# A change to a kernel

A Trainium2 kernel in raw Bass. Each change is traced through the code before it is run; then its result is given, and at the end why.

## The inputs

From the reference program:

~~~python
D_MODEL = 1024
BATCH = 1
SEQ = 256
DEPTH = 2
CTX_LEN = 256
GRID_W = 64
MLA_HEADS = 8
QK_NOPE_DIM = 64
QK_ROPE_DIM = 32
QK_HEAD_DIM = QK_NOPE_DIM + QK_ROPE_DIM
V_HEAD_DIM = 64
Q_LORA_RANK = 256
KV_LORA_RANK = 128
MLA_OUT = MLA_HEADS * V_HEAD_DIM
CONV_DIM = 512
CONV_K = 3
IN_SPLITS = [Q_LORA_RANK,
             Q_LORA_RANK + KV_LORA_RANK,
             Q_LORA_RANK + KV_LORA_RANK + QK_ROPE_DIM,
             Q_LORA_RANK + KV_LORA_RANK + QK_ROPE_DIM + CONV_DIM,
             Q_LORA_RANK + KV_LORA_RANK + QK_ROPE_DIM + 2 * CONV_DIM]
D_IN = Q_LORA_RANK + KV_LORA_RANK + QK_ROPE_DIM + 3 * CONV_DIM
KV_COL_START = Q_LORA_RANK
KV_COL_END = Q_LORA_RANK + KV_LORA_RANK + QK_ROPE_DIM
MIX_WIDTH = MLA_OUT + CONV_DIM
D_FF = 2816
N_MOD = 9
ROPE_BASE = 10000.0
EPS = 1e-6
Q_BLOCK = 128
ATTN_SCALE = 1.0 / math.sqrt(QK_HEAD_DIM)
DEPTH_2 = 1
D_MIX = D_MODEL
ML_HEADS = 4
ML_HEAD_DIM = 128
ML_WIDTH = ML_HEADS * ML_HEAD_DIM
HG_HEADS = 4
CONV_W = 3
def setup_inputs(seed=0):
    out = dict(first_inputs(seed))
    for name, value in second_inputs(seed + 1).items():
        if name != "x":
            out[name + "_2"] = value
    return out
def setup_inputs(seed=0):
    import zlib
    import numpy as np
    out = dict(_drawn_inputs(seed))
    spreads = {}
    factors = {'ctx': 3.245,
     'b_ada': 3.037,
     'q_norm_w': 8.0,
     'kv_norm_w': 8.0,
     'norm1_w_2': 2.976,
     'mlstm_norm_w_2': 14.704,
     'hgrn_lb_logits_2': 8.0,
     'hgrn_norm_w_2': 3.113,
     'norm2_w_2': 6.541}
    for name, (base, spread) in spreads.items():
        noise = np.random.default_rng([zlib.crc32(name.encode()), seed]).standard_normal(out[name].shape)
        drawn = base * np.exp(spread * noise) if base else spread * noise
        out[name] = __import__('jax').numpy.asarray(drawn.astype(out[name].dtype))
    for name, factor in factors.items():
        out[name] = (out[name] * factor).astype(out[name].dtype)
    return out
~~~

## The kernel

This version passes the check below. Parts that the changes do not touch are left out, as marked.

~~~python
from contextlib import ExitStack
import numpy as np
import concourse.bass as bass
from concourse import mybir
F32 = mybir.dt.float32
F32R = mybir.dt.float32r
U32 = mybir.dt.uint32
ACT = mybir.ActivationFunctionType
ALU = mybir.AluOpType
AX_X = mybir.AxisListType.X
P = 128
D = 1024
KC = D // P
CTX, LAT = 256, 256
T = CTX + LAT
FF = 2816
FC = FF // P
DEPTH = 2
N_MOD, N_MOD_2 = 9, 6
HEADS, NOPE, ROPE, VD = 8, 64, 32, 64
# ... lines 21 to 25 left out
EPS = 1e-6
SCALE = QK ** -0.5
UNIT = 2 * P
# ... lines 29 to 31 left out
N_SCALED = 3
MH = 4
MSCALE = P ** -0.5
# ... lines 35 to 49 left out
EARLY_CONSTS = 3 * P + 32 + 2 * LAT + 1
CONSTS, N_CONSTS = _columns(
# ... lines 52 to 54 left out
GROUPS = (KC, KC, FC - 2 * KC)
SIDES = {"ada0": N_MOD * D // UNIT, "ada1": N_MOD * D // UNIT, "mod": N_MOD_2 * D // UNIT}
# ... lines 57 to 60 left out
COLUMNS = [(name, j) for name, n in SIDES.items() for j in range(n * UNIT // P)
           if (name, j * P // UNIT) not in SIDE_UNITS]
# ... lines 63 to 68 left out
def sums_before(n):
    return sum(conditions(column) for column in COLUMNS[:n])
# ... lines 71 to 73 left out
    for name, first in (("10", 3), ("20", 2), ("11", 2)):
# ... lines 75 to 98 left out
AT = {unit: at for at, unit in enumerate(ORDER)}
# ... lines 100 to 120 left out
def build_program(nc, stream, sides_in, columns_in, cond_in, x_in, ctx2_in, params_in, consts_in, out, until=None):
    with ExitStack() as stack:
        def sb(name, shape):
            return stack.enter_context(nc.sbuf_tensor(name, shape, F32))
        raw = [sb(f"raw{s}", [P, KC, UNIT]) for s in range(RING)]
        x = sb("x", [P, KC, T])
        squares = sb("squares", [P, 4, T])
# ... lines 128 to 130 left out
        late = sb("late", [P, max(N_CONSTS - EARLY_CONSTS, 2 * D)])
        cond_rows = late[:, 0:2 * D].rearrange("p (c k) -> p c k", c=2)
        column_slots = sb("columns_raw", [P, COLUMN_RING, D])
        columns_raw = [column_slots[:, s, :] for s in range(COLUMN_RING)]
        cond = sb("cond", [P, KC, CENTRE + 32])
        mods = [sb(f"mod_{name}", [P, n * UNIT // P, 2]) for name, n in SIDES.items()]
# ... lines 137 to 143 stand in the diff
        shift_strip = sb("shift_strip", [P, KC, 34])
        w_hi = stack.enter_context(nc.sbuf_tensor("w_hi", [P, 2, KC, P], F32R))
        w_lo = stack.enter_context(nc.sbuf_tensor("w_lo", [P, 2, KC, P], F32R))
        with ExitStack() as shared:
            h_hi = shared.enter_context(nc.sbuf_tensor("h_hi", [P, KC, T], F32R))
            h_lo = shared.enter_context(nc.sbuf_tensor("h_lo", [P, KC, T], F32R))
# ... lines 150 to 153 left out
        bank = [stack.enter_context(nc.psum_tensor(f"bank{b}", [P, 512], F32)) for b in range(8)]
        sems = {}
        def sem(name):
            if name not in sems:
                sems[name] = stack.enter_context(nc.semaphore(name))
            return sems[name]
        def param(name, a=0, n=None):
            first, width = PARAMS[name]
            return params[:, first + a:first + a + (width - a if n is None else n)]
        def const(name, a=0, n=None, rows=P):
            first, width = CONSTS[name]
            held, first = (consts, first) if first < EARLY_CONSTS else (late, first - EARLY_CONSTS)
            return held[0:rows, first + a:first + a + (width - a if n is None else n)]
        ident, ones = const("ident"), const("ones")
# ... lines 168 to 173 left out
        column_done = sem("column_done")
# ... lines 175 to 179 left out
        x_updated = sem("x_updated")
        UPDATES = [f"{s}{i}" for i in range(DEPTH) for s in ("ffn1", "mix", "ffn2")]
        BANKED = UPDATES + ["mix_b", "ffn_b"]
        NORMS = [(f"norm{n + 1}{i}", 3 * i + n, CTX if i == DEPTH - 1 and n == 2 else 0)
# ... lines 184 to 186 left out
        NORM_AT = {name: n for n, (name, _, _) in enumerate(NORMS)}
        UPDATED = {name: updates for name, updates, _ in NORMS}
        START = {name: t0 for name, _, t0 in NORMS}
# ... lines 190 to 192 left out
        TURNED_BANK = (6, 7, 0, 1)
        SUM_BANK, SPREAD_BANK = 4, 5
        norm_rms, norm_rinv = small[:, 64:68], small[:, 68:72]
        ADDED = KC - 2
        square_sum = rinv
        norm_diag = rms
        def earlier(name, counts):
            return sum(1 for n, (other, _, t0) in enumerate(NORMS) if n < NORM_AT[name] and counts(other, t0))
        def modulated(name, t0):
            return not name.startswith("final")
# ... lines 203 to 209 stand in the diff
            return bank[6 if name == "norm10" else SUM_BANK]
        def raw_parts(name, kc=KC):
            return (1 if START[name] else 2) * kc + sum((1 if START[other] else 2) * KC for other in DELAYED[:DELAYED.index(name)])
# ... lines 213 to 216 left out
        areas = [((lambda kc: h_hi[:, kc, :]), (lambda kc: h_lo[:, kc, :])),
                 ((lambda kc: hidden_hi[:, TAIL + kc, :]), (lambda kc: hidden_lo[:, TAIL + kc, :]))]
        OPERAND_AREA = {"norm10": 1, "norm20": 0, "norm30": 0, "norm11": 1, "norm21": 0, "norm31": 0, "norm_a": 0}
        RAW_AREA = {"norm10": 0, "norm20": 1, "norm30": 1, "norm11": 0, "norm21": 1, "norm31": 1}
# ... lines 221 to 226 left out
        unit_bias = small[:, 76:84].rearrange("p (s c) -> p s c", s=2)
        delayed_bias = [[[unit_bias[:, sub, 2 * u + which:2 * u + which + 1] for which in range(2)] for sub in range(2)]
# ... lines 229 to 238 stand in the diff
            return KC * (UPDATES.index(update) if update in UPDATES else 3 * DEPTH + 1 + BANKED.index(update) - 3 * DEPTH)
        IN_BANK = (0, 1, 2, 3) + (6, 7, 2, 3) * 3
# ... lines 241 to 244 left out
        class Chain:
            def __init__(self, engine, name):
                self.engine, self.sem, self.n = engine, sem(name), 0
            def mark(self, instruction):
                self.n += 1
                instruction.then_inc(self.sem, 1)
                return self.n
            def wait(self, n):
                self.engine.wait_ge(self.sem, n)
            def link(self, instruction):
                self.wait(self.mark(instruction))
# ... lines 256 to 314 left out
        gate_h = column_slots.rearrange("p s (k t) -> p (s k) t", t=LAT)
# ... lines 316 to 323 left out
        border_squares = [arena[:, kc, 0:CTX] for kc in range(KC)]
        ctx_h = [arena[:, KC + kc, 0:CTX] for kc in range(KC)]
        ctx_rms, ctx_rinv, rms_row = arena[:, 2 * KC, 0:CTX], arena[:, 2 * KC + 1, 0:CTX], arena[0:1, 2 * KC + 2, 0:CTX]
# ... lines 327 to 343 left out
        def modulation(name, kc, which):
            if name in ("norm_a", "norm_b"):
                mod, j = mods[2], ("norm_a", "norm_b").index(name)
            else:
                mod, j = mods[int(name[5])], int(name[4]) - 1
            shift = KC * 3 * j + kc
            return scales[:, kc, which:which + 1], mod[:, shift, which:which + 1]
# ... lines 351 to 391 left out
        def _(pe):
# ... lines 393 to 399 left out
                    pe.wait_ge(sem("rms_ready"), At.norms)
# ... lines 401 to 467 left out
                pe.wait_ge(sem("square_added"), adds_before(name) + adds(name))
# ... lines 469 to 471 left out
                last.then_inc(sem("norm_summed"), 1)
                At.norms = n + 1
            def spread_scale(name):
                pe.wait_ge(sem("rinv_ready"), DELAYED.index(name) + 1)
                for tc in range((T - START[name]) // P):
                    last = nc.tensor.matmul(sum_bank(name)[:, tc * P:(tc + 1) * P], norm_rinv[:, tc:tc + 1].broadcast_to([P, P]),
                                            ident, start=True, stop=True, skip_group_check=True)
                last.then_inc(sem("rinv_spread"), 1)
                At.delayed = DELAYED.index(name) + 1
            def raw_unit(name, unit, accs, start, marks, at):
                n, t0, k = NORM_AT[name], START[name], DELAYED.index(name)
                hi, lo = normed(start, RAW_AREA[name])
# ... lines 484 to 521 left out
            def bias_sums(k, at):
# ... lines 523 to 525 left out
                for u in range(RAW_UNITS):
                    full_wait(pe, at + u)
                    for kc in range(KC):
                        g = 32 * (kc % 4)
                        last = nc.tensor.matmul(bank[BIAS_BANK][g:g + 32, 0:UNIT], shift_strip[:, kc, 2 - 2 * u:34 - 2 * u],
                                                raw[(at + u) % RING][:, kc, :],
                                                start=u == 0 and kc < 4, stop=u == 1 and kc >= 4, skip_group_check=True)
# ... lines 533 to 555 stand in the diff
                n, t0 = NORM_AT[name], START[name]
                pe.wait_ge(sem("side_done"), At.turned)
                for k, part in enumerate((square_sum, squares[:, 2, :], squares[:, 3, :])):
                    if k == 0:
                        pe.wait_ge(sem("square_added"), adds_before(name) + adds(name))
                    else:
                        pe.wait_ge(sem("square_ready"), KC * n + ADDED + k)
# ... lines 563 to 567 left out
                last.then_inc(sem("norm_summed"), 1)
                At.norms = n + 1
                pe.wait_ge(sem("diag_ready"), diags_before(name) + (T - t0) // P)
                nc.tensor.matmul(bank[SPREAD_BANK][:, 0:T - t0], ones, norm_diag[:, 0:T - t0], start=True, stop=True)\
                    .then_inc(sem("rinv_spread"), 1)
            def swiglu(name, norm, norm_after):
                f, t0 = FFNS.index(name), START[norm]
                operand = normed(t0, OPERAND_AREA[norm])
                def pair(p):
# ... lines 577 to 585 left out
                    if p == 0:
                        _, last = joint_product(accs, [operand] * 2, await_chunk)
# ... lines 588 to 597 left out
            def down(name, update, hidden_before, t0, norm_after):
                before = KC * BANKED.index(update)
                operand = (lambda kc: hidden_parts(name, kc)[0][:, t0:]), (lambda kc: hidden_parts(name, kc)[1][:, t0:])
                for j in range(4 * len(GROUPS)):
                    at = AT[f"down{name}", j]
                    g, pair_of_chunks = j % len(GROUPS), j // len(GROUPS)
                    full_wait(pe, at)
                    if name == "21" and j == CTX_SUM:
                        pe.wait_ge(sem("ctx_added"), KC - 1)
                        nc.tensor.matmul(bank[SUM_BANK][:, 0:CTX], ones, border_squares[0], start=True, stop=True)\
                            .then_inc(sem("ctx_summed"), 1)
# ... lines 609 to 621 stand in the diff
                    full_wait(pe, AT[name, j])
                    if j == 0 and await_chunk:
# ... lines 624 to 626 left out
                    if j == 3:
                        pe.wait_ge(x_updated, before_updates(update) + 2)
# ... lines 629 to 746 left out
            def projections():
                def await_chunk(part, kc):
                    pe.wait_ge(sem(part), h_before("norm_a") + kc + 1)
                full_wait(pe, AT["gate", 0])
                full_wait(pe, AT["in", 0])
                pe.wait_ge(sem("ctx_ready"), KC)
# ... lines 753 to 758 stand in the diff
                    if m >= 1:
                        pe.wait_ge(sem("value_moved"), m)
                    for c in range(4):
                        last = nc.tensor.transpose(bank[4][:, c * P:(c + 1) * P], squares[:, m % 2, c * P:(c + 1) * P], ident)
# ... lines 763 to 775 left out
            def hgrn():
# ... lines 777 to 809 left out
                def ctx_product(hd):
                    for d in range(2):
                        for c in range(2):
                            last = nc.tensor.matmul(bank[hd][:, c * LAT:(c + 1) * LAT], hg_ctx_keys[d][:, hd, c * P:(c + 1) * P],
                                                    hg_queries[d][:, hd, :], start=d == 0 and c == 0, stop=d == 1,
                                                    skip_group_check=True)
# ... lines 816 to 838 left out
            def mlstm():
                pe.wait_ge(sem("late_consts"), 16)
# ... lines 841 to 845 left out
                        last = nc.tensor.matmul(bank[2][:, at:at + MH], u_rows[d][:, c * P:(c + 1) * P], const("ident", 0, MH, rows=MH),
                                                start=True, stop=True)
                    for b in range(2):
                        at = 2 * 4 * MH + MH * (2 * d + b)
                        last = nc.tensor.matmul(bank[2][:, at:at + MH], floor_rows[d][:, b * P:(b + 1) * P], const("ident", 0, MH, rows=MH),
                                                start=True, stop=True)
# ... lines 852 to 876 left out
                for n in range(2 * MH):
# ... lines 878 to 885 left out
                    for b in range(2):
                        chunks = [c for c in range(4) if c < 2 or lat_valid(d, c - 2)[0] <= b * P < lat_valid(d, c - 2)[1]]
# ... lines 888 to 897 left out
            def conv_ffn():
# ... lines 899 to 905 left out
                                pe.wait_ge(sem("h_ready"), h_before("norm_b") + kc + 1)
# ... lines 907 to 911 left out
                pe.sem_inc(sem("up_moved"), 3)
# ... lines 913 to 916 left out
            pe.sem_inc(sem("pair_moved"), 3)
# ... lines 918 to 922 left out
            for i in range(DEPTH):
                swiglu(f"1{i}", f"norm1{i}", f"norm2{i}")
# ... lines 925 to 931 stand in the diff
                out_product("out", "mix_b", CTX, "norm_b",
                            lambda part, kc: pe.wait_ge(sem("mixed_b" if part == "h_ready" else "out_high"), kc + 1))
                conv_ffn()
        @block.scalar
        def _(act):
# ... lines 937 to 939 left out
            def convert(at, sub, chunks=KC):
                buffer = At.half % 2
                full_wait(act, at)
                if At.half:
                    act.wait_ge(half_begun, At.half)
                nc.scalar.activation(w_hi[:, buffer, 0:chunks, :], raw[at % RING][:, 0:chunks, sub * P:(sub + 1) * P], ACT.Copy)\
                    .then_inc(half_high, 1)
                At.half += 1
            def side(b):
# ... lines 949 to 951 left out
                nc.scalar.activation(side_row[:, :], bank[ROW_BANK][:, 0:UNIT], ACT.Copy).then_inc(sem("side_row"), 1)
            def cond_silu(b):
                act.wait_ge(loaded, 32 + 16 * (b + 1))
                nc.scalar.activation(late[:, 0:2 * D], late[:, 0:2 * D], ACT.Silu).then_inc(sem("cond_rows"), 1)
            def square(name, kc):
# ... lines 957 to 967 stand in the diff
                    act.wait_ge(sem("ctx2_loaded"), 16)
                for kc in range(2 * (n - CTX_SQUARES), 2 * (n - CTX_SQUARES) + 2):
                    if 0 <= kc < KC:
                        nc.scalar.activation(border_squares[kc], x[:, kc, 0:CTX], ACT.Square).then_inc(sem("ctx_squared"), 1)
# ... lines 972 to 976 left out
                if 0 <= kc < KC:
# ... lines 978 to 980 left out
                    nc.scalar.activation(h_hi[:, kc, 0:CTX], ctx_h[kc], ACT.Copy).then_inc(sem("ctx_high"), 1)
# ... lines 982 to 989 left out
            def delayed_norm(name, first, second, third):
# ... lines 991 to 1003 left out
                act.wait_ge(sem("norm_summed"), n + 1)
                nc.scalar.activation(norm_rms[:, 0:(T - t0) // P], sum_bank(name)[:, 0:(T - t0) // P], ACT.Sqrt, bias=const("eps"),
                                     scale=1.0 / D).then_inc(sem("rms_ready"), 1)
                if k:
                    convert(second, 0)
                act.wait_ge(sem("rinv_spread"), n + 1)
# ... lines 1010 to 1013 left out
                for kc in range(KC + 1):
# ... lines 1015 to 1017 left out
                    if kc == 5:
                        act.wait_ge(sem("bias_sum"), k + 1)
                        nc.scalar.activation(side_row[:, :], bank[BIAS_BANK][:, 0:UNIT], ACT.Copy).then_inc(sem("bias_row"), 1)
                convert(third, 0)
            def modulate(name, kc):
                hi = areas[OPERAND_AREA[name]][0]
                t0 = START[name]
                if t0 == 0 and kc < KC:
                    act.wait_ge(sem("h_scaled"), h_before(name) + kc + 1)
                    s, b = modulation(name, kc, 1)
                    own.mark(nc.scalar.activation(scaled[:, kc % N_SCALED, 0:CTX], scaled[:, kc % N_SCALED, 0:CTX], ACT.Identity, bias=b, scale=s))
                if kc > 0:
                    act.wait_ge(sem("h_lat_ready"), h_before(name) + kc)
                    own.wait(own.n - (1 if kc < KC and t0 == 0 else 0))
                    nc.scalar.activation(hi(kc - 1)[:, t0:], scaled[:, (kc - 1) % N_SCALED, t0:], ACT.Copy).then_inc(sem("h_high"), 1)
            def norm(name, squared=0, then=None):
                n, t0 = NORM_AT[name], START[name]
# ... lines 1035 to 1045 stand in the diff
                    return
                for kc in range(KC + 1):
                    if t0 == 0 and kc < KC:
                        act.wait_ge(sem("h_scaled"), h_before(name) + kc + 1)
                        s, b = modulation(name, kc, 1)
                        own.mark(nc.scalar.activation(squares[:, kc % 4, 0:CTX], squares[:, kc % 4, 0:CTX], ACT.Identity, bias=b, scale=s))
                    if kc > 0:
                        act.wait_ge(sem("h_lat_ready"), h_before(name) + kc)
# ... lines 1054 to 1059 stand in the diff
                    act.wait_ge(sem("pair_ready"), p + (UP * f + 1))
                    nc.scalar.activation(squares[:, j, t0:], bank[PAIR_BANKS[j][0]][:, 0:T - t0], ACT.Silu).then_inc(sem("silu_ready"), 1)
                def delayed_silu(p=0):
# ... lines 1063 to 1068 left out
                def high(p, j):
                    act.wait_ge(sem("pair_moved"), p + (UP * f + 4))
                    nc.scalar.activation(hidden_parts(name, p)[0][:, t0:], squares[:, j, t0:], ACT.Copy).then_inc(sem("hidden_high"), 1)
# ... lines 1072 to 1161 left out
                    act.wait_ge(sem("h_ready"), h_before(f"norm2{i}") + KC)
# ... lines 1163 to 1189 left out
                nc.scalar.activation(gate_tmp[0], gate_tmp[0], ACT.Ln, bias=const("ones", 0, 1)).then_inc(sem("gate_log"), 1)
# ... lines 1191 to 1280 left out
                nc.scalar.activation(hg_sums, hg_sums, ACT.Sqrt, bias=const("eps"), scale=1.0 / P).then_inc(sem("hg_rms"), 1)
# ... lines 1282 to 1310 left out
                nc.scalar.activation(ml_sums, ml_sums, ACT.Sqrt, bias=const("eps"), scale=1.0 / P).then_inc(sem("ml_rms"), 1)
# ... lines 1312 to 1337 left out
            def conv_ffn():
# ... lines 1339 to 1348 left out
                def gate(p, j):
# ... lines 1350 to 1375 left out
            nc.scalar.activation(small[:, 72:73], const("eps"), ACT.Sqrt)
            side(0)
            for i in range(DEPTH):
# ... lines 1379 to 1390 stand in the diff
                norm("norm_b", ADDED)
                conv_ffn()
                norm("final2", ADDED)
        @block.vector
        def _(dve):
# ... lines 1396 to 1398 left out
            def convert(at, sub, chunks=KC):
                buffer = At.half % 2
                dve.wait_ge(half_high, At.half + 1)
                nc.vector.tensor_tensor(w_lo[:, buffer, 0:chunks, :], raw[at % RING][:, 0:chunks, sub * P:(sub + 1) * P],
                                        w_hi[:, buffer, 0:chunks, :].bitcast(F32), ALU.subtract).then_inc(half_ready, 1)
                At.half += 1
            def side(b):
# ... lines 1406 to 1409 left out
                bias = param("b_ada0", 2 * j, 2 * n).rearrange("p (n q) -> p n q", q=2).unsqueeze(3).broadcast_to([P, n, 2, 2])
# ... lines 1411 to 1418 left out
            def column(n):
# ... lines 1420 to 1422 left out
                bias = param("b_mod" if name == "mod" else f"b_{name}", j, 1)
# ... lines 1424 to 1452 left out
            def raw_low(name, kc):
                for k, (which, a, b) in enumerate(halves(name)):
                    hi, lo = (part(kc)[:, a:b] for part in areas[RAW_AREA[name]])
# ... lines 1456 to 1460 left out
                dve.wait_ge(sem("square_ready"), KC * n + kc + 1)
                dve.wait_ge(sem("square_added"), adds_before(name) + kc - 1)
                nc.vector.tensor_tensor(square_sum[:, t0:], square_sum[:, t0:], squares[:, kc % 4, t0:], ALU.add).then_inc(sem("square_added"), 1)
            def delayed_norm(name, first, second, third):
# ... lines 1465 to 1473 left out
                dve.wait_ge(sem("rms_ready"), n + 1)
# ... lines 1475 to 1480 left out
                hi, lo = areas[OPERAND_AREA[name]]
                before = h_before(name)
                for kc in range(KC + 2):
                    if kc < KC:
                        if kc >= N_SCALED:
                            dve.wait_ge(sem("h_ready"), before + kc - N_SCALED + 1)
                        nc.vector.tensor_tensor(scaled[:, kc % N_SCALED, t0:], x[:, kc, t0:], norm_scale[:, t0:], ALU.mult)\
                            .then_inc(sem("h_scaled"), 1)
                    if 1 <= kc <= KC:
                        dve.wait_ge(sem("h_scaled"), before + kc)
                        s, b = modulation(name, kc - 1, 0)
                        target = scaled[:, (kc - 1) % N_SCALED, CTX:]
                        nc.vector.tensor_scalar(target, target, s, b, ALU.mult, ALU.add).then_inc(sem("h_lat_ready"), 1)
                    if kc >= 2:
                        c = kc - 2
                        dve.wait_ge(sem("h_high"), before + c + 1)
                        nc.vector.tensor_tensor(lo(c)[:, t0:], scaled[:, c % N_SCALED, t0:], hi(c)[:, t0:].bitcast(F32), ALU.subtract)\
                            .then_inc(sem("h_ready"), 1)
# ... lines 1499 to 1502 left out
                nc.vector.tensor_copy(small[:, 76:84], bank[BIAS_BANK][:, UNIT:UNIT + 8]).then_inc(sem("bias_moved"), 1)
            def gate_factors(which, j, factor):
                first = KC * (3 * j + 2)
                modulated_by(which, first, KC)
                own.link(nc.vector.tensor_scalar(gates[:, :, :], mods[which][:, first:first + KC, :], factor, None, ALU.mult))
# ... lines 1508 to 1520 stand in the diff
                    convert(*then)
                dve.wait_ge(sem("rinv_spread"), n + 1)
                factor = bank[SPREAD_BANK][:, 0:T - t0]
                if name.startswith("final"):
                    for kc in range(KC):
                        nc.vector.scalar_tensor_tensor(x[:, kc, t0:], x[:, kc, t0:], param(name, kc, 1), factor,
                                                       ALU.mult, ALU.mult).then_inc(x_updated, 1)
                    return
                split = name != "norm_b"
                before = h_before(name)
                marks = []
                for kc in range(KC + 2):
                    if kc < KC:
                        target = gate_h[:, kc, :] if split else h[:, kc, t0:]
                        nc.vector.tensor_tensor(target, x[:, kc, t0:], factor, ALU.mult).then_inc(sem("h_scaled"), 1)
                    if 1 <= kc <= KC:
                        dve.wait_ge(sem("h_scaled"), before + kc)
                        s, b = modulation(name, kc - 1, 0)
                        target = gate_h[:, kc - 1, :] if split else h[:, kc - 1, CTX:]
                        nc.vector.tensor_scalar(target, target, s, b, ALU.mult, ALU.add)\
                            .then_inc(sem("h_lat_ready" if split else "h_ready"), 1)
                    if split and kc >= 2:
                        c = kc - 2
                        dve.wait_ge(sem("h_high"), before + c + 1)
                        dve.wait_ge(sem("h_lat_ready"), before + c + 1)
# ... lines 1546 to 1551 stand in the diff
                    dve.wait_ge(sem("silu_ready"), p + (UP * f + 1))
                    nc.vector.tensor_tensor(squares[:, j, t0:], squares[:, j, t0:], bank[PAIR_BANKS[j][1]][:, 0:T - t0], ALU.mult)\
# ... lines 1554 to 1559 left out
                def delayed_product(p=0):
                    dve.wait_ge(sem("bias_moved"), DELAYED.index(norm_name) + 1)
# ... lines 1562 to 1568 left out
                def rest(p, j):
                    dve.wait_ge(sem("hidden_high"), p + (UP * f + 1))
                    hi, lo = hidden_parts(name, p)
# ... lines 1572 to 1599 left out
            def update_chunk(name, kc, t0):
                dve.wait_ge(sem("acc_ready"), KC * BANKED.index(name) + kc + 1)
                acc = bank[OUT_BANK[kc]]
                for start, which in ((0, 1), (CTX, 0)):
                    if start >= t0:
                        last = nc.vector.scalar_tensor_tensor(x[:, kc, start:start + CTX], acc[:, start - t0:start - t0 + CTX],
                                                              gates[:, kc, which:which + 1], x[:, kc, start:start + CTX],
                                                              ALU.mult, ALU.add)
                last.then_inc(x_updated, 1)
# ... lines 1609 to 1614 stand in the diff
                    kc = n - CTX_SCALED
                    nc.vector.tensor_tensor(ctx_h[kc], x[:, kc, 0:CTX], ctx_rinv, ALU.mult).then_inc(sem("ctx_scaled"), 1)
                if 0 <= n - CTX_LOW < KC:
# ... lines 1618 to 1621 left out
            def down(name, update, t0, which, j_gate, factor, norm_after, ahead=()):
                delayed = norm_after in DELAYED
                for n in range(2 * 4 * len(GROUPS)):
# ... lines 1625 to 1628 left out
                    if n < len(ahead):
                        ahead[n]()
                    if name == "21":
# ... lines 1632 to 1637 stand in the diff
                    if done >= 0 and done // 2 % len(GROUPS) == len(GROUPS) - 1:
                        update_chunk(update, 2 * (done // 2 // len(GROUPS)) + done % 2, t0)
# ... lines 1640 to 1666 left out
            def mla_and_conv(i):
                tag, t0 = f"mix{i}", CTX if i == DEPTH - 1 else 0
                def delayed_latents(u=0):
                    dve.wait_ge(sem("latent_sum"), 4 * i + 2 * u + 2)
                    for sub in range(2):
                        c, first = 2 * u + sub, t0 if u == 0 else 0
                        target = latent[:, c, :] if c < 3 else q_heads[:, HEADS, :]
# ... lines 1674 to 1808 left out
            def qk_conv(group, c):
# ... lines 1810 to 1812 left out
                for source, target, rows, cols in windows:
                    source, target = (a.rearrange("p (r c) -> p r c", c=cols) for a in (source, target))
                    own.link(nc.vector.tensor_scalar(target, source, param("qk_conv", KC * 4 + 4 * group + c, 1), None, ALU.mult))
                    for tap, (ro, co), (ri, ci) in taps(rows, cols):
                        to = target[:, ro, co]
# ... lines 1818 to 1835 left out
            def diagonal_keys(c):
                nc.vector.tensor_tensor(hg_diagonal[:, c, :], hg_keys[0][:, c, :], hg_keys[1][:, c, :], ALU.add).then_inc(sem("hg_diagonal"), 1)
# ... lines 1838 to 1845 left out
            def projections():
                own.link(nc.vector.memset(v_ml[:, :, :, P:V1], 1.0))
                dve.wait_ge(sem("gate_sum"), 1)
# ... lines 1849 to 1854 stand in the diff
                        gate_rows(0)
                    if 18 <= n < 26:
# ... lines 1857 to 1867 left out
                dve.sem_inc(sem("hg_query_updated"), 1)
                dve.sem_inc(sem("hg_key_updated"), 1)
            def hgrn():
                dve.wait_ge(sem("late_consts"), 16)
# ... lines 1872 to 1878 left out
                def update(what, level):
# ... lines 1880 to 1883 left out
                    for d in range(2):
                        target, half = (hg_queries[d], 1 - d) if what == "query" else (hg_keys[d], d)
                        part = blocks(target, size)[:, :, :, half, :]
                        other = totals(size)[d][:, :, :, 1 - half].unsqueeze(3).broadcast_to(shape)
# ... lines 1888 to 2060 left out
            dve.sem_inc(sem("scales_ready"), 1)
            for i in range(DEPTH):
                t0 = CTX if i == DEPTH - 1 else 0
                down(f"1{i}", f"ffn1{i}", 0, i, 0, 0.5, f"norm2{i}", swiglu(f"1{i}", f"norm1{i}"))
                mla_and_conv(i)
# ... lines 2066 to 2075 stand in the diff
                mlstm()
                gate_factors(2, 0, 1.0)
# ... lines 2078 to 2081 left out
                norm("final2")
        @block.gpsimd
        def _(pool):
# ... lines 2085 to 2091 stand in the diff
                        pool.wait_ge(sem("square_added"), adds_before(name) + kc - 1)
                    first = squares[:, 0, t0:] if kc == 1 else square_sum[:, t0:]
                    nc.gpsimd.tensor_tensor(square_sum[:, t0:], first, squares[:, kc % 4, t0:], ALU.add).then_inc(sem("square_added"), 1)
            add_squares("norm10")
            for i in range(DEPTH):
# ... lines 2097 to 2118 left out
                if i == DEPTH - 1 and until is None:
                    for kc in range(1, KC):
                        pool.wait_ge(sem("ctx_squared"), kc + 1)
# ... lines 2122 to 2128 stand in the diff
def columns(v):
    v = np.asarray(v)
    return v.reshape(-1, P).T
def lay_params(a):
    out = np.zeros((P, N_PARAMS), np.float32)
    def put(name, value, rows=P):
        first, width = PARAMS[name]
# ... lines 2136 to 2158 left out
def lay_consts():
    out = np.zeros((P, N_CONSTS), np.float32)
    def put(name, value, first_row=0):
        first, _ = CONSTS[name]
# ... lines 2163 to 2263 left out
~~~

## The check

Each version is built for the chip and then run in the instruction-level simulator with its race detector on. The run must end, and the outputs must be finite and agree with the reference within bounds. A version can fail by a data race, a semaphore race, a deadlock, NaN or inf, wrong values, a read of memory that it has not written, or a refusal by the build. The simulator fills memory that was never written with NaN and refuses most reads of bytes that still belong to an earlier tile. The race detector takes semaphore waits and drains, with what follows from them, as order. Queue order serves between TensorE's matmuls and transposes, except in the row-tile case below; on another engine it does not order a compute instruction's write after an earlier compute instruction's read, whatever the distance. It also counts as data races, when nothing orders them, two engines on one PSUM bank and 32-partition quadrant, reads included; two matmuls from different row tiles of one tiling mode into one bank and quadrant; and two Pool instructions in which different Q7 cores both read or both write the same 16 partitions, the cores being counted from each operand's start partition. A wait on an engine's compute instruction covers its earlier compute instructions. Most reads of SBUF or PSUM bytes last written under another tensor's name are refused, padding included.

## Change 1, to the kernel above

~~~diff
--- before.py
+++ after.py
@@ -137,7 +137,7 @@
         scales = sb("scales", [P, KC, 2])
         gates = sb("gates", [P, KC, 2])
         side_row = sb("side_row", [P, UNIT])
-        small = sb("small", [P, 84])
+        small = sb("small", [P, 116])
         scratch = sb("scratch", [P, N_SCALED + 1, T])
         scaled, rms = scratch[:, 0:N_SCALED, :], scratch[:, N_SCALED, :]
         column_products = [scratch[:, 2 * c:2 * c + 2, :].rearrange("p a t -> p (a t)") for c in range(2)]
@@ -203,7 +203,7 @@
         DELAYED = ["norm10", "norm20", "norm30", "norm11", "norm21", "norm31"]
         DELAYED_FFN = [name for name in DELAYED if name[4] != "2"]
         def adds(name):
-            return KC - 1 if name in DELAYED else 0 if name == "norm_a" else ADDED - 1
+            return KC - 1 if name in DELAYED else {"final1": KC, "norm_a": 0}.get(name, ADDED - 1)
         def adds_before(name):
             return sum(adds(other) for other, _, _ in NORMS[:NORM_AT[name]])
         def sum_bank(name):
@@ -229,10 +229,15 @@
                         for u in range(RAW_UNITS)]
         BIAS_BANK = 5
         norm_scale = rms
+        sum_weights = small[:, 96:112].rearrange("p (k w) -> p k w", w=2)
+        eps_squared = small[:, 112:113]
+        JOINED_BANK, FACTOR_BANK, FINAL_BANK = 5, 4, 7
         def h_before(name):
             return KC * earlier(name, modulated)
         def joint(name):
             return name[:5] in ("norm1", "norm2", "norm3") or name == "norm_a"
+        def sums_done(name):
+            return sum(1 for other, _, _ in NORMS[:NORM_AT[name]] if other not in ("final1", "norm_a"))
         def diags_before(name):
             return sum((T - t0) // P for other, _, t0 in NORMS[:NORM_AT[name]] if other not in DELAYED)
         def before_updates(update):
@@ -533,23 +538,23 @@
                         if k == u == 0 and kc == KC - 1:
                             last.then_inc(unit_begun, 1)
                 last.then_inc(sem("bias_sum"), 1)
-            def border_norm_sum(name):
-                n, t0 = NORM_AT[name], START[name]
-                for kc in range(KC):
-                    pe.wait_ge(sem("square_ready"), KC * n + kc + 1)
-                    last = nc.tensor.matmul(bank[SUM_BANK][:, 0:LAT], ones, border_squares[kc], start=kc == 0, stop=kc == KC - 1)
-                    if kc == 0:
+            def joined_sums(kc):
+                first = START["final1"]
+                pe.wait_ge(sem("square_ready"), KC * NORM_AT["final1"] + kc + 1)
+                if kc == 0:
+                    pe.wait_ge(sem("sum_weights"), 1)
+                for tc in range((T - first) // P):
+                    last = nc.tensor.matmul(bank[JOINED_BANK][:, 2 * tc:2 * tc + 2], squares[:, kc % 4, first + tc * P:first + (tc + 1) * P],
+                                            sum_weights[:, kc, :], start=kc == tc == 0, stop=kc == KC - 1, skip_group_check=True)
+                    if kc == KC - 1 and tc == 0:
                         last.then_inc(half_begun, 1)
-                last.then_inc(sem("norm_summed"), 1)
-                At.norms = n + 1
-                pe.wait_ge(sem("rms_ready"), n + 1)
-                for tc in range((T - t0) // P):
-                    last = nc.tensor.matmul(bank[SUM_BANK][:, CTX + tc:CTX + tc + 1], rms_row[:, tc * P:(tc + 1) * P], ones[0:1, 0:1],
-                                            start=True, stop=True, skip_group_check=True)
-                last.then_inc(sem("rms_turned"), 1)
-                pe.wait_ge(sem("diag_ready"), diags_before(name) + (T - t0) // P)
-                for tc in range((T - t0) // P):
-                    last = nc.tensor.matmul(bank[SPREAD_BANK][:, tc * P:(tc + 1) * P], norm_rinv[:, tc:tc + 1].broadcast_to([P, P]), ident,
+                last.then_inc(sem("square_added"), 1)
+            def joined_spread(name, to):
+                chunks = (T - START[name]) // P
+                first = chunks if name == "final1" else 0
+                pe.wait_ge(sem("diag_ready"), diags_before("final1") + chunks * (2 if name == "final1" else 1))
+                for tc in range(chunks):
+                    last = nc.tensor.matmul(bank[to][:, tc * P:(tc + 1) * P], norm_rinv[:, first + tc:first + tc + 1].broadcast_to([P, P]), ident,
                                             start=True, stop=True, skip_group_check=True)
                 last.then_inc(sem("rinv_spread"), 1)
             def norm_sum(name):
@@ -609,13 +614,21 @@
                     pe.wait_ge(sem("hidden_ready"), hidden_before + min(KC * (g + 1), FC) if j < len(GROUPS) else hidden_before + FC)
                     if j == 3 * len(GROUPS):
                         pe.wait_ge(x_updated, before_updates(update) + 2)
+                    if norm_after == "final1" and g == 2 and j > len(GROUPS):
+                        for kc in (2 * pair_of_chunks - 2, 2 * pair_of_chunks - 1):
+                            joined_sums(kc)
                     for sub in range(2):
                         c = 2 * pair_of_chunks + sub
                         last = split_product(bank[OUT_BANK[c]][:, 0:T - t0], At.half, operand, GROUPS[g], KC * g, sub == 0,
                                              g == 0, g == len(GROUPS) - 1)
                         if g == len(GROUPS) - 1:
                             last.then_inc(sem("acc_ready"), 1)
-                if norm_after not in DELAYED:
+                if norm_after == "final1":
+                    joined_sums(KC - 2)
+                    joined_sums(KC - 1)
+                    At.norms = NORM_AT["norm_a"] + 1
+                    joined_spread("norm_a", FACTOR_BANK)
+                elif norm_after not in DELAYED:
                     norm_sum(norm_after)
             def out_product(name, update, t0, norm_after, await_chunk=None):
                 for j in range(4):
@@ -753,6 +766,7 @@
                 gate, first = joint_product([bank[6][:, :], bank[0][:, 0:LAT]], [normed(0), normed(CTX)], await_chunk, 2)
                 gate.then_inc(sem("gate_sum"), 1)
                 first.then_inc(sem("projection_sum"), 1)
+                joined_spread("final1", FINAL_BANK)
                 def turn(n):
                     m = V_HALVES.index(n)
                     pe.wait_ge(sem("projected"), n + 1)
@@ -925,7 +939,6 @@
                 mla_and_conv(i)
                 swiglu(f"2{i}", f"norm3{i}", f"norm1{i + 1}" if i + 1 < DEPTH else "final1")
             if until is None:
-                border_norm_sum("norm_a")
                 projections()
                 hgrn()
                 mlstm()
@@ -957,11 +970,8 @@
                 n, t0, u = NORM_AT[name], START[name], UPDATED[name]
                 if u > 0:
                     act.wait_ge(x_updated, KC * (u - 1) + kc + 1)
-                if name == "norm_a":
-                    nc.scalar.activation(border_squares[kc], x[:, kc, t0:], ACT.Square).then_inc(sem("square_ready"), 1)
-                    return
                 if kc >= 4:
-                    act.wait_ge(sem("square_added"), adds_before(name) + max(1, kc - 4))
+                    act.wait_ge(sem("square_added"), adds_before(name) + (kc - 3 if name == "final1" else max(1, kc - 4)))
                 nc.scalar.activation(squares[:, kc % 4, t0:], x[:, kc, t0:], ACT.Square).then_inc(sem("square_ready"), 1)
             def context_norm(n):
                 if n == CTX_SQUARES:
@@ -1035,11 +1045,9 @@
                 nc.scalar.activation(small[:, 72:73], const("eps"), ACT.Sqrt)
                 for kc in range(squared, KC):
                     square(name, kc)
-                act.wait_ge(sem("norm_summed"), n + 1)
-                target, sums = (rms_row, bank[SUM_BANK][0:1, 0:LAT]) if name == "norm_a" else \
-                    (norm_rms[:, 0:(T - t0) // P], bank[SUM_BANK][:, 0:(T - t0) // P])
-                nc.scalar.activation(target, sums, ACT.Sqrt, bias=const("eps", rows=1 if name == "norm_a" else P), scale=1.0 / D)\
-                    .then_inc(sem("rms_ready"), 1)
+                act.wait_ge(sem("norm_summed"), sums_done(name) + 1)
+                nc.scalar.activation(norm_rms[:, 0:(T - t0) // P], bank[SUM_BANK][:, 0:(T - t0) // P], ACT.Sqrt, bias=const("eps"),
+                                     scale=1.0 / D).then_inc(sem("rms_ready"), 1)
                 if then is not None:
                     convert(*then)
                 if not modulated(name, t0) or name == "norm_b":
@@ -1054,6 +1062,24 @@
                         own.wait(own.n - (1 if kc < KC and t0 == 0 else 0))
                         nc.scalar.activation(areas[OPERAND_AREA[name]][0](kc - 1)[:, t0:], gate_h[:, kc - 1, :], ACT.Copy)\
                             .then_inc(sem("h_high"), 1)
+            def joined_norm():
+                chunks = (T - START["final1"]) // P
+                sums = bank[JOINED_BANK][:, 0:2 * chunks].rearrange("p (c w) -> p w c", w=2)
+                for kc in range(ADDED, KC):
+                    square("final1", kc)
+                act.sem_inc(sem("square_ready"), KC)
+                nc.scalar.activation(small[:, 72:73], const("eps"), ACT.Sqrt)
+                act.wait_ge(sem("square_added"), adds_before("final1") + KC)
+                nc.scalar.activation(norm_rms[:, 0:chunks], sums[:, 1, :], ACT.Sqrt, bias=eps_squared, scale=1.0 / D).then_inc(sem("rms_ready"), 1)
+                nc.scalar.activation(norm_rms[:, chunks:2 * chunks], sums[:, 0, :], ACT.Sqrt, bias=const("eps"), scale=1.0 / D)\
+                    .then_inc(sem("rms_ready"), 1)
+                convert(AT["gate", 0], 0)
+                act.wait_ge(column_done, sums_before(len(COLUMNS)))
+                act.dma_start(late[:, 0:N_CONSTS - EARLY_CONSTS], consts_in[:, EARLY_CONSTS:]).then_inc(sem("late_consts"), 16)
+                convert(AT["in", 0], 0)
+                for kc in range(KC):
+                    act.wait_ge(sem("h_lat_ready"), h_before("norm_a") + kc + 1)
+                    nc.scalar.activation(h_hi[:, kc, CTX:], gate_h[:, kc, :], ACT.Copy).then_inc(sem("h_high"), 1)
             def swiglu(name, norm_name, norm_after):
                 f, t0 = FFNS.index(name), START[norm_name]
                 def silu(p, j):
@@ -1379,12 +1405,8 @@
                 swiglu(f"1{i}", f"norm1{i}", f"norm2{i}")
                 mla_and_conv(i)
                 swiglu(f"2{i}", f"norm3{i}", f"norm1{i + 1}" if i + 1 < DEPTH else "final1")
-            norm("final1", ADDED)
             if until is None:
-                convert(AT["gate", 0], 0)
-                act.wait_ge(column_done, sums_before(len(COLUMNS)))
-                act.dma_start(late[:, 0:N_CONSTS - EARLY_CONSTS], consts_in[:, EARLY_CONSTS:]).then_inc(sem("late_consts"), 16)
-                norm("norm_a", 0, (AT["in", 0], 0))
+                joined_norm()
                 projections()
                 hgrn()
                 mlstm()
@@ -1508,13 +1530,9 @@
             def norm(name, then=None):
                 n, t0 = NORM_AT[name], START[name]
                 chunks = (T - t0) // P
-                if name == "norm_a":
-                    dve.wait_ge(sem("rms_turned"), 1)
-                    nc.vector.reciprocal(norm_rinv[:, 0:chunks], bank[SUM_BANK][:, CTX:CTX + chunks]).then_inc(sem("diag_ready"), chunks)
-                else:
-                    dve.wait_ge(sem("rms_ready"), n + 1)
-                    own.link(nc.vector.reciprocal(norm_rinv[:, 0:chunks], norm_rms[:, 0:chunks]))
-                for tc in range(chunks) if name != "norm_a" else ():
+                dve.wait_ge(sem("rms_ready"), n + 1)
+                own.link(nc.vector.reciprocal(norm_rinv[:, 0:chunks], norm_rms[:, 0:chunks]))
+                for tc in range(chunks):
                     nc.vector.tensor_scalar(norm_diag[:, tc * P:(tc + 1) * P], ident, norm_rinv[:, tc:tc + 1], None, ALU.mult)\
                         .then_inc(sem("diag_ready"), 1)
                 if then is not None:
@@ -1546,6 +1564,31 @@
                         hi, lo = areas[OPERAND_AREA[name]]
                         nc.vector.tensor_tensor(lo(c)[:, t0:], gate_h[:, c, :], hi(c)[:, t0:].bitcast(F32), ALU.subtract)\
                             .then_inc(sem("h_ready"), 1)
+            def joined_norm():
+                n, chunks = NORM_AT["final1"], (T - START["final1"]) // P
+                for part in range(2):
+                    some = slice(part * chunks, (part + 1) * chunks)
+                    dve.wait_ge(sem("rms_ready"), n + part + 1)
+                    nc.vector.reciprocal(norm_rinv[:, some], norm_rms[:, some]).then_inc(sem("diag_ready"), chunks)
+                convert(AT["gate", 0], 0)
+                convert(AT["in", 0], 0)
+                dve.wait_ge(sem("rinv_spread"), n + 1)
+                before, hi, lo = h_before("norm_a"), *areas[OPERAND_AREA["norm_a"]]
+                for kc in range(KC + 2):
+                    if kc < KC:
+                        nc.vector.tensor_tensor(gate_h[:, kc, :], x[:, kc, CTX:], bank[FACTOR_BANK][:, 0:LAT], ALU.mult).then_inc(sem("h_scaled"), 1)
+                    if 1 <= kc <= KC:
+                        dve.wait_ge(sem("h_scaled"), before + kc)
+                        s, b = modulation("norm_a", kc - 1, 0)
+                        nc.vector.tensor_scalar(gate_h[:, kc - 1, :], gate_h[:, kc - 1, :], s, b, ALU.mult, ALU.add).then_inc(sem("h_lat_ready"), 1)
+                    if kc >= 2:
+                        c = kc - 2
+                        dve.wait_ge(sem("h_high"), before + c + 1)
+                        nc.vector.tensor_tensor(lo(c)[:, CTX:], gate_h[:, c, :], hi(c)[:, CTX:].bitcast(F32), ALU.subtract).then_inc(sem("h_ready"), 1)
+            def final_update(kc):
+                dve.wait_ge(sem("rinv_spread"), NORM_AT["norm_a"] + 1)
+                nc.vector.scalar_tensor_tensor(x[:, kc, CTX:], x[:, kc, CTX:], param("final1", kc, 1), bank[FINAL_BANK][:, 0:LAT],
+                                               ALU.mult, ALU.mult).then_inc(x_updated, 1)
             def swiglu(name, norm_name):
                 f, t0 = FFNS.index(name), START[norm_name]
                 def product(p, j):
@@ -1609,6 +1652,7 @@
             def context_norm(n):
                 if n == CTX_RINV:
                     factors(2, 0, ("norm_a",))
+                    own.link(nc.vector.tensor_tensor(scales[:, :, 0], scales[:, :, 0], param("final1"), ALU.mult))
                     dve.wait_ge(sem("ctx_rms"), 1)
                     own.link(nc.vector.reciprocal(ctx_rinv, ctx_rms))
                 if 0 <= n - CTX_SCALED < KC:
@@ -1632,6 +1676,12 @@
                         context_norm(n)
                     if n == 3:
                         gate_factors(which, j_gate, factor)
+                        if norm_after == "final1":
+                            own.mark(nc.vector.memset(sum_weights[:, :, 0], 1.0))
+                            own.mark(nc.vector.memset(eps_squared, EPS * EPS))
+                            own.link(nc.vector.tensor_tensor(sum_weights[:, :, 1], param("final1"), param("final1"), ALU.mult))
+                            own.link(nc.vector.tensor_scalar(sum_weights[:, :, 1], sum_weights[:, :, 1], EPS, None, ALU.add))
+                            dve.sem_inc(sem("sum_weights"), 1)
                         if delayed:
                             delayed_factors(norm_after)
                     done = n - 1
@@ -1849,6 +1899,8 @@
                 own.link(nc.vector.tensor_scalar(squares[:, 3, :], bank[6][:, :], param("gate_b"), None, ALU.add))
                 for n in range(len(HALVES_B) - 1):
                     convert(AT["in", (n + 1) // 2], (n + 1) % 2)
+                    if n < KC:
+                        final_update(n)
                     if 8 <= n < 16:
                         qk_conv((n - 8) // 4, n % 4)
                     if n == 18:
@@ -2066,10 +2118,8 @@
                 gate_factors(i, 1, 1.0)
                 out_product(f"out{i}", f"mix{i}", t0, f"norm3{i}")
                 down(f"2{i}", f"ffn2{i}", t0, i, 2, 0.5, f"norm1{i + 1}" if i + 1 < DEPTH else "final1", swiglu(f"2{i}", f"norm3{i}"))
-            norm("final1")
             if until is None:
-                convert(AT["gate", 0], 0)
-                norm("norm_a", (AT["in", 0], 0))
+                joined_norm()
                 bounds_of_decay()
                 projections()
                 hgrn()
@@ -2085,7 +2135,7 @@
             own = Chain(pool, "gpsimd_own")
             def add_squares(name):
                 n, t0 = NORM_AT[name], START[name]
-                pool.wait_ge(sem("norm_summed"), n) if n else None
+                pool.wait_ge(sem("norm_summed"), sums_done(name)) if n else None
                 for kc in range(1, ADDED):
                     pool.wait_ge(sem("square_ready"), KC * n + kc + 1)
                     if kc > 1:
@@ -2122,7 +2172,8 @@
                         if kc > 1:
                             pool.wait_ge(sem("ctx_added"), kc - 1)
                         nc.gpsimd.tensor_tensor(border_squares[0], border_squares[0], border_squares[kc], ALU.add).then_inc(sem("ctx_added"), 1)
-                add_squares(f"norm1{i + 1}" if i + 1 < DEPTH else "final1")
+                if i + 1 < DEPTH:
+                    add_squares(f"norm1{i + 1}")
             if until is None:
                 add_squares("norm_b")
                 add_squares("final2")
~~~

### Trace

1. Hunks in order.
- `small` grows from 84 to 116 columns.
- `adds("final1")` becomes 8.
- New views are `sum_weights` (small 96:112) and `eps_squared` (112). New bank names are 5, 4 and 7, and `sums_done` is added.
- PE: `border_norm_sum` goes; `joined_sums` and `joined_spread` arrive. `down` calls them, and `projections` spreads final1 into bank 7.
- ACT: the norm_a square goes, the ring wait becomes `kc - 3`, `norm_summed` uses `sums_done`, and `joined_norm` is added.
- DVE: the norm_a branch goes; `joined_norm`, `final_update`, a scaling of `scales[:, :, 0]`, and the writes of the weights arrive.
- Pool: the final1 additions go, and its wait uses `sums_done`.

2. Algebra. The old path computes r = 1/sqrt(S1/D+eps), then normalises x·w·r. The combined factor is 1/sqrt(S2/D + eps·S1/D + eps²), where S2 = sum x²w². The weights are `w*w + EPS`, the scale is 1/D and the bias is `EPS * EPS`, so the value agrees. w itself enters through `scales[:, :, 0] *= param("final1")`, which is the latent column; context uses column 1. `final_update` still applies w and the plain factor to x.

3. Shapes. `START["final1"]` is CTX, since `norm_a` and `final1` work on 256 latents, giving 2 chunks. Each matmul takes lhsT [128,128] and rhs [128,2], writing columns 0:2 and 2:4 of bank 5. Only kc=tc=0 has start. Its zero region is the whole bank, so the tc=1 first product finds clear bits and overwrites, and later ones add, as the Trainium skill's PSUM page states. The view `p w c` gives column 1 as the joint sums (0:2 of `norm_rms`) and column 0 as the plain sums (2:4). Four columns fit 64:68.

4. Who writes the new small columns? DVE at n == 3 of `down("21")`: memset, memset, product, addition of EPS. Both links wait on completion and cover the memsets; then `sem_inc(sum_weights)`. PE waits for it at kc == 0, after n == 3. ACT reads `eps_squared` after `square_added`, which PE raises later. This closes.

5. Trips of `joined_sums`: j=5 takes kc 0,1; j=8 takes 2,3; j=11 takes 4,5; after the loop 6,7. DVE updates chunks 0,1 at done 4,5, chunks 2,3 at 10,11, and chunks 4,5 at 16,17. Does PE at j=5 wait for a square that ACT issues too late? PE has begun halves up to 9, so ACT can pass convert 10 and stops at 11. Chunk 1 is updated near half 6, leaving about four halves. The ACT lines that place the squares are left out, so the exact margin is not visible. Ring: kc=4 waits for one increment, the product of kc 0, and kc=7 waits for four. Slots are freed correctly.

6. `square_added`: norm31 ends at 42 and PE adds 8 to reach 50. ACT waits for `adds_before("final1") + KC` = 50. norm_b starts from 50, since norm_a adds 0. Pool's first norm_b increment waits for `square_ready` of norm_b, long after PE's. No mixing.

7. `square_ready`: final1 brings 48 to 56, then `act.sem_inc(sem("square_ready"), KC)` brings 64, what norm_b expects. Can this increment overtake squares 6 and 7? The Trainium skill's PSUM page says a sequencer-only increment waits only for dispatch of earlier engine instructions. PE waits for 55 and 56 here; if the increment came at 54, both would pass early. On that reading this is a hazard. Under the check, "A wait on an engine's compute instruction covers its earlier compute instructions", and all these increments come from ACT in queue order. Whether `sem_inc` counts as such an instruction is not printed. It stays the weak point.

8. `rms_ready`: 6 before, then 7 (joint) and 8 (plain). DVE waits for 7 and 8. PE's `At.norms` of 8 is met by these. `norm_summed`: six delayed norms, so norm_b waits for 7 and final2 for 8. Pool waits for 6 and 7. Consistent.

9. `diag_ready`: delayed norms count nothing, so the waits are 2 for norm_a and 4 for final1; norm_b starts at 4. `rinv_spread`: the norm_a spread makes 7, matching DVE's `n + 1`; the final1 spread makes 8, matching `NORM_AT["norm_a"] + 1`; norm_b waits for 9.

10. `half_begun`: the removed border sum gave one increment; `joined_sums(7)` gives one at tc 0, after the last down product. ACT's second convert can then proceed. The count is unchanged by this exchange.

11. Bank 4: the norm_a factors are written after `diag_ready`, which follows ACT's later work and so its context read. DVE reads them for eight chunks. The next writes are transposes in `turn`, after `joint_product` has waited for every `h_ready`; the last of these follows DVE's last factor read. Closed. Bank 5: norm31's bias reads lie before `hidden_ready`. `OUT_BANK` is left out, so a shared use cannot be tested.

12. Bank 7: the spread follows the joint product, hence all DVE work of `joined_norm`. Could projections write bank 7 while `final_update(5)` reads it? `IN_BANK` has 16 entries, too few for the more than 26 halves of B, so it belongs to the first mixer. B's own bank choice is left out; the printed ones are 6, 0 and 4.

13. x: `final_update` overwrites latents that DVE read in `gate_h` products. Queue order would not serve on DVE, but the `rinv_spread` of 8 comes after PE waited for all `h_ready`, which follow those reads. ACT's reads precede through `square_ready`. `x_updated` still gains 8 before mix_b.

14. `gate_h` reuses the column slots. DVE's `convert(AT["in", 0], 0)` waits for an ACT copy issued after `column_done`, so the columns are finished. In-place scaling waits for `h_scaled`; ACT waits for `h_lat_ready`; DVE's low part waits for `h_high`. Closed.

15. `scales` multiplication: it reads what `factors` wrote, and whether `factors` ends with a wait is left out. The old following reciprocal did not depend on it. The write to column 0 is disjoint from ACT's reads of column 1.

16. Weighing. Every count, factor and bank turnover that is printed closes. The riskiest access is PE's read of squares 6 and 7 beside the unlinked `act.sem_inc`; it rests on ACT's order, and if the detector treats that increment as free of earlier squares the failure is a semaphore race. The riskiest new write, x in `final_update`, is closed by the `rinv_spread` wait. The forecast is a pass, with the semaphore race the main alternative.

Verdict before the run: it passes the check (chance of passing: 57 in 100).

### Result

The version failed with a semaphore race.

~~~text
SemaphoreRace: Activation (I-15193) increments semaphore 168:square_ready from 56 to 64 and is not ordered after PE (I-10308)'s wait for it >= 55, which can be met by Activation (I-15189) (incremented it to 55) and also by this update: on hardware the wait may pass after either.
~~~

## Trying a fix

Step 7 found it: `act.sem_inc(sem("square_ready"), KC)` is Activation's update from 56 to 64, unordered after PE's `joined_sums(6)` wait for 55. The increment must follow that wait and the one for 56; the existing `square_added` wait for 50 supplies both.

~~~diff
--- before.py
+++ after.py
@@ -1068,7 +1068,7 @@
                 for kc in range(ADDED, KC):
                     square("final1", kc)
-                act.sem_inc(sem("square_ready"), KC)
                 nc.scalar.activation(small[:, 72:73], const("eps"), ACT.Sqrt)
                 act.wait_ge(sem("square_added"), adds_before("final1") + KC)
+                act.sem_inc(sem("square_ready"), KC)
                 nc.scalar.activation(norm_rms[:, 0:chunks], sums[:, 1, :], ACT.Sqrt, bias=eps_squared, scale=1.0 / D).then_inc(sem("rms_ready"), 1)
                 nc.scalar.activation(norm_rms[:, chunks:2 * chunks], sums[:, 0, :], ACT.Sqrt, bias=const("eps"), scale=1.0 / D)\
~~~

PE raises `square_added` to 50 on a `joined_sums(7)` matmul, after its waits for 55 and 56, so the moved increment follows both. Nobody needs 64 before `norm_b`, so no deadlock arises; totals and memory stay unchanged. The remaining risk is a second fault behind the first: a left-out bank choice in the projections around bank 7, or the ordering inside `factors`. Chance of passing: 77 in 100.

The patched version passed the check.

The pass confirms that waiting for `square_added` at 50 before the bulk increment removes the race, with no further fault in the check; the patched version was not run on a chip. It cures the fault. The try's "The increment must follow that wait and the one for 56" is stricter than the rule: an increment ordered after the completion of squares 6 and 7, whose increments those waits count, would be safe too. Putting the increment behind the first `Sqrt` too is unavoidable only in this placing, not needed for order. The joined norm stays whole. The forecast's risks around bank 7 and `factors` were guesses at left-out lines, and no fault showed there.

## Why change 1 failed

For a wait for at least a count, a further increment is safe when it is ordered after that wait, or after the increments that the wait counted. This is settled from the tools' source. The message shows only the first half, and the bulk increment had neither order.

Before the change the eight steps of norm_a came from its own squares, each through `then_inc` on the `activation`. Such an increment fires when its instruction completes, so it came after the increments of the squares before it. The change replaced them with a sequencer increment, which has no such tie.

A chip could be harmed too (not run). The Trainium skill's PSUM page says a sequencer-only increment waits only for dispatch of earlier engine instructions. With square 6 or 7 in flight, the added 8 would release PE onto unfinished `squares` slots 2 and 3, giving wrong sums.

The trace in hindsight. Step 7 found the line and the arithmetic, then let it go with "all these increments come from ACT in queue order". It applied "A wait on an engine's compute instruction covers its earlier compute instructions", although a bare `sem_inc` is not an engine instruction and no wait on the squares stood before it; the skill page it cited says it need not wait for their completion. It also did not ask whether ACT had waited for anything that PE signals after its last two waits. The printed order answers that: the `sem_inc` stood above the `square_added` wait. The check names semaphore races as a fault without defining them, so the doubt in step 7 deserved more weight than it got.

Step 16 repeated the error by ranking the race as an alternative and forecasting a pass. Step 5 rests its margin on an approximate count, "about four halves", and proves nothing; the pass of the patched version does not turn that estimate into a count. The recounts in steps 6 and 7 and the semaphore totals in steps 8 and 9 hold.

To carry over. When a change replaces a norm's per-chunk increments with one bulk `sem_inc` to keep a running count, check, for each wait that it could meet early, that it is ordered after that wait or after the increments which that wait counts. A wait of the issuing engine can give either order, and an increment attached to a later compute instruction of the producing engine gives the second. For a bare `sem_inc`, queue order behind the real producers is not enough.
